# A change to a kernel

A Trainium2 kernel in raw Bass. Each change is traced through the code before it is run; then its result is given, and at the end why.

## The inputs

From the reference program:

~~~python
D_MODEL = 1024
BATCH = 1
SEQ = 256
DEPTH = 1
D_PLE = 256
HEAD_DIM = 64
ROPE_DIM = HEAD_DIM // 4
ROPE_THETA = 500000.0
N_HEADS_A = 8
N_HEADS_B = 8
WIDTH_A = N_HEADS_A * HEAD_DIM
WIDTH_B = N_HEADS_B * HEAD_DIM
N_IDX_HEADS = 8
IDX_DIM = 64
TOPK_MAX = 256
Q_BLOCK = 128
EPS = 1e-6
NEG = -1e30
SPLITS = (WIDTH_A, HEAD_DIM, HEAD_DIM, WIDTH_A,
          N_IDX_HEADS * IDX_DIM, IDX_DIM, N_IDX_HEADS,
          WIDTH_B, WIDTH_B, WIDTH_B, N_HEADS_B, WIDTH_B)
D_IN = sum(SPLITS)
DEPTH_2 = 2
N_MIXERS = 2
MEM_LEN = 256
MEM_HEADS = 4
MEM_WIDTH = MEM_HEADS * HEAD_DIM
TOK_WIDTH = D_MODEL - MEM_WIDTH
MOBA_HEADS = TOK_WIDTH // HEAD_DIM
MOBA_BLOCK = 256
MOBA_TOPK = 3
Q_CHUNK = 128
POOL_WINDOWS = (2, 4, 8, 16)
POOL_GROUPS = len(POOL_WINDOWS)
POOL_GROUP_WIDTH = TOK_WIDTH // POOL_GROUPS
D_FF = 4 * D_MODEL
ROPE_THETA_2 = 10000.0
NEG_2 = -1e30
N_POOL_LAYERS = (DEPTH_2 + 1) // 2
N_MOBA_LAYERS = DEPTH_2 // 2
_drawn_inputs = setup_inputs
def setup_inputs(seed=0):
    out = dict(first_inputs(seed))
    for name, value in second_inputs(seed + 1).items():
        if name != "x":
            out[name + "_2"] = value
    return out
def setup_inputs(seed=0):
    import zlib
    import numpy as np
    out = dict(_drawn_inputs(seed))
    spreads = {}
    factors = {'g_post': 4.299,
     'g_ple': 4.56,
     'g_mem_2': 8.0,
     'moba_q_gain_2': 8.0,
     'moba_k_gain_2': 8.0,
     'mem_q_gain_2': 8.0,
     'mem_k_gain_2': 8.0}
    for name, (base, spread) in spreads.items():
        noise = np.random.default_rng([zlib.crc32(name.encode()), seed]).standard_normal(out[name].shape)
        drawn = base * np.exp(spread * noise) if base else spread * noise
        out[name] = __import__('jax').numpy.asarray(drawn.astype(out[name].dtype))
    for name, factor in factors.items():
        out[name] = (out[name] * factor).astype(out[name].dtype)
    return out
~~~

## The kernel

This version passes the check below. Parts that the changes do not touch are left out, as marked.

~~~python
from contextlib import ExitStack
import numpy as np
import concourse.bass as bass
from concourse import mybir
ALU = mybir.AluOpType
ACT = mybir.ActivationFunctionType
AX = mybir.AxisListType
F32 = mybir.dt.float32
F32R = mybir.dt.float32r
BF16 = mybir.dt.bfloat16
P = 128
S = 256
# ... lines 13 to 18 left out
IN_BLOCKS = [(1152 + 440 * b, 440) for b in range(6)] + [(384 * b, 384) for b in range(3)]
NBLK_IN = len(IN_BLOCKS)
NBLK_LOOP = 4
CIN = IN_BLOCKS[0][1]
CB = 512
UNIT = 4 * CB
# ... lines 25 to 33 left out
GW = TOKW // 4
GC = GW // 2
# ... lines 36 to 39 left out
RAW_IN = 4
RING = 4
# ... lines 42 to 51 left out
U_FF0 = U_OUT0 + 4
U_MOBA0 = U_FF0 + 4 * FF
# ... lines 54 to 114 left out
G_H = 0
G_MERGED = G_H + 4
# ... lines 117 to 128 left out
GAIN_PRE, GAIN_MIX, GAIN_MEM, GAIN_MLP, GAIN_HEAD = 0, 8, 24, 40, 56
def build(nc, a, out):
    with ExitStack() as ctx:
        def sb(name, shape, dt=F32):
            return ctx.enter_context(nc.sbuf_tensor(name, shape, dt))
        def sem(name):
            return ctx.enter_context(nc.semaphore(name))
        raw = sb("raw", [P, RAW, UNIT])
        w_hi = sb("w_hi", [P, RING, UNIT], F32R)
# ... lines 138 to 141 left out
        a_hi, a_lo = a_both[:, :, 0, :], a_both[:, :, 1, :]
# ... lines 143 to 146 left out
        qk = sb("qk", [P, 2, S])
        k_shared = sb("k_shared", [P, S])
# ... lines 149 to 175 left out
        lower_banks = [ctx.enter_context(nc.psum_tensor(f"bank{i}", [P, 512], F32)) for i in range(4)]
        upper_banks = ctx.enter_context(nc.psum_tensor("bank4", [P, 4, 512], F32))
        bank = [b[:, :] for b in lower_banks] + [upper_banks[:, i, :] for i in range(4)]
        b_t, b_io, b_tr = bank[2], bank[3], bank[6:8]
        b_hid = bank[4:8]
        def bank_mixed(q, t):
            return (bank[t], bank[4 + 2 * t])[q]
        def group_bank(g):
            if g - G_MLP0 in (2, 3) or g - G_MLP1 in (2, 3):
                return bank[g % 2]
            if G_TOK0 <= g < G_MLP0:
                return bank[5 + (g - G_TOK0) % 2]
            return bank[4 + g] if g < 4 else b_tr[g % 2]
# ... lines 189 to 200 left out
        landing = [raw[:, 0, :], raw[:, 1, :], m[:, 0:UNIT], m[:, UNIT:2 * UNIT]]
# ... lines 202 to 213 left out
        hidden = tok[:, 0, :].rearrange("p (k n) -> p k n", k=4)
        raw_landed = [sem(f"raw_landed{i}") for i in range(RAW_IN)]
        hi_ready, lo_ready, unit_used = sem("hi_ready"), sem("lo_ready"), sem("unit_used")
        free_a, free_v = sem("banks_free_a"), sem("banks_free_v")
        tr_ready, tr_hi, tr_lo = sem("tr_ready"), sem("tr_hi"), sem("tr_lo")
        x_landed, const_landed, mem_landed, p_landed, bc_landed = (sem(n) for n in (
            "x_landed", "const_landed", "mem_landed", "p_landed", "bc_landed"))
        pool_landed, x_again, out_landed = sem("pool_landed"), sem("x_again"), sem("out_landed")
        consts_made, gains_tr, gains_made = sem("consts_made"), sem("gains_tr"), sem("gains_made")
        sq_done, rstd_done = sem("sq_done"), sem("rstd_done")
        qk_tr, qk_cp, gate_tr, gate_th, gate_cp = (sem(n) for n in ("qk_tr", "qk_cp", "gate_tr", "gate_th", "gate_cp"))
        idx_acc, sel_made, zeros_made, v_made = sem("idx_acc"), sem("sel_made"), sem("zeros_made"), sem("v_made")
        rope_idx, rope_dsa = sem("rope_idx"), sem("rope_dsa")
        f_abs, f_ln, f_log, c_ready, c_made = sem("f_abs"), sem("f_ln"), sem("f_log"), sem("c_ready"), sem("c_made")
        s_ready, max_done, exp_done, p_ready, pt_ready, pt_cp_a, pt_cp_v, pv_done = (sem(n) for n in (
            "s_ready", "max_done", "exp_done", "p_ready", "pt_ready", "pt_cp_a", "pt_cp_v", "pv_done"))
        pair_tmp, pair_hi, pair_lo = sem("pair_tmp"), sem("pair_hi"), sem("pair_lo")
        memk_made, memq_made, moba_made = sem("memk_made"), sem("memq_made"), sem("moba_made")
# ... lines 232 to 237 stand in the diff
        d_ready, y_ready, y_made = sem("d_ready"), sem("y_ready"), sem("y_made")
        ff_up = sem("ff_up")
        ff_part, ff_sum = sem("ff_part"), sem("ff_sum")
        ff_sq, ff_hi, ff_lo, rstd_sq = sem("ff_sq"), sem("ff_hi"), sem("ff_lo"), sem("rstd_sq")
        head_sum, ident_made, head_sq = sem("head_sum"), sem("ident_made"), sem("head_sq")
        act_chain, vec_chain, pool_chain = sem("act_chain"), sem("vec_chain"), sem("pool_chain")
        class Linker:
            def __init__(self, eng, chain):
                self.eng, self.chain, self.n = eng, chain, 0
            def step(self):
                self.n += 1
                return self.chain, 1
            def wait(self):
                self.eng.wait_ge(self.chain, self.n)
            def __call__(self, ins):
                ins.then_inc(*self.step())
                self.wait()
        def pair_cols(pr):
# ... lines 256 to 280 left out
        def k_of(n):
            return k_shared[:, :] if kind_of(n) in ("idx", "dsa") else qk[:, 1, :]
# ... lines 283 to 288 left out
        def out_of(n):
            return bank[5 if n == RUN2[0] else 7][:, 0:S]
        def second_keys(n):
            return b_io[:, 0:2 * width0(n)], slice(2 * S, 2 * S + 2 * width0(n))
# ... lines 293 to 296 left out
        def unit_source(u):
            def cut(w, half_, c, n=CB):
                return w.rearrange("(k p) n -> p k n", p=P)[:, 4 * half_:4 * half_ + 4, c * n:c * n + n]
            if u < U_MERGE:
                c, n = IN_BLOCKS[u // 2]
                return a["w_in"][0].rearrange("(k p) n -> p k n", p=P)[:, 4 * (u % 2):4 * (u % 2) + 4, c:c + n]
            if U_MERGE <= u < U_BR:
                return cut(a["w_merge"][0], u % 2, (u - U_MERGE) // 2)
            if U_BR <= u < U_WO:
                return cut(a["w_branch_b" if u < U_BR + 2 else "w_branch_a"][0], 0, (u - U_BR) % 2)
            if U_WO <= u < U_KV1:
                return cut(a["w_out"][0], (u - U_WO) % 2, (u - U_WO) // 2)
            if u == U_PLE:
                return a["w_ple"][0].rearrange("(k p) n -> p k n", p=P)
            if U_GATE <= u < U_KV0:
                return cut(a["w_ple_gate"][0], (u - U_GATE) % 2, (u - U_GATE) // 2)
            if U_KV0 <= u < U_POOL:
                return cut(a["w_mem_kv_2"][0], u - U_KV0, 0)
            if U_POOL <= u < U_OUT0:
                return cut(a["w_in_pool_2"][0], (u - U_POOL) % 2, 1 - (u - U_POOL) // 2)
            if U_OUT0 <= u < U_FF0:
                return cut(a["w_out_2"][0], (u - U_OUT0) % 2, (u - U_OUT0) // 2)
            if U_MOBA0 <= u < U_OUT1:
                n = u - U_MOBA0
                i, j = MOBA_BLOCKS[n // 2]
                w = a["w_in_moba_2"][0].rearrange("(k p) (j n) -> p k j n", p=P, n=S)
                return w[:, 4 * (n % 2):4 * (n % 2) + 4, i:j + 1:j - i, :]
            if U_KV1 <= u < U_PLE:
                return cut(a["w_mem_kv_2"][1], u - U_KV1, 0)
            if U_OUT1 <= u < U_FF1:
                kts, c = OUT1_KTILES[(u - U_OUT1) // 2], (u - U_OUT1) % 2
                w = a["w_out_2"][1].rearrange("(k p) n -> p k n", p=P)
                return [w[:, kt:kt + 2, c * CB:c * CB + CB] for kt in kts[::2]]
            base, lay = (U_FF0, 0) if u < U_MOBA0 else (U_FF1, 1)
            r = u - base
            if r < 2:
                return cut(a["w_ff1_2"][lay], r, 0)
            i, r = divmod(r - 2, 4)
            if r < 2 and i < FF - 1:
                return cut(a["w_ff1_2"][lay], r, i + 1)
            return a["w_ff2_2"][lay].rearrange("(i k p) n -> p i k n", p=P, k=4)[:, i, :, (r % 2) * CB:(r % 2) * CB + CB]
# ... lines 338 to 347 left out
        def unit_size(u):
            return 4 * IN_BLOCKS[u // 2][1] if u < U_MERGE else UNIT
        def normed_heads(what):
            if what.startswith("memk"):
                v = memkv[:, int(what[4]), :, 0:S]
            elif what.startswith("memq"):
# ... lines 354 to 357 left out
            return v.rearrange("p t (n d) -> p t n d", d=HD)
        block = ctx.enter_context(nc.Block())
        @block.sync
        def _(sp):
            def load(u, slot, src, n):
                ahead = RAW_IN if isinstance(u, int) and u < U_MERGE else RAW
                if not isinstance(u, int) or u >= ahead:
                    sp.wait_ge(lo_ready, u - ahead + 1)
                if isinstance(src, list):
                    for j, part in enumerate(src):
                        sp.dma_start(landing[slot][:, j * 2 * CB:(j + 1) * 2 * CB].rearrange("p (k n) -> p k n", k=2), part)\
                            .then_inc(raw_landed[slot], 16)
                elif len(src.shape) == 3:
                    sp.dma_start(landing[slot][:, 0:n].rearrange("p (k n) -> p k n", k=src.shape[1]), src)\
                        .then_inc(raw_landed[slot], 16)
                else:
                    dst = landing[slot][:, 0:n].rearrange("p (k j n) -> p k j n", k=src.shape[1], j=2)
                    for j in range(2):
                        sp.dma_start(dst[:, :, j, :], src[:, :, j, :]).then_inc(raw_landed[slot], 16)
# ... lines 377 to 394 stand in the diff
                load_plain(base, base + 2)
                with sp.Fori(0, FF - 1) as i:
                    for r in range(2):
                        load(base + 2 + 4 * i + r, (base + r) % RAW,
                             w1[:, 4 * r:4 * r + 4, bass.ds(i * CB + CB, CB)], UNIT)
                    for r in range(2):
# ... lines 401 to 407 stand in the diff
            sp.wait_ge(x_half, X_FF1 + 1)
            sp.dma_start(out[0].rearrange("(t p) n -> p t n", p=P)[:, :, 0:CB], x[:, :, 0:CB]).then_inc(out_landed, 16)
            for t in range(NT):
                sp.wait_ge(x_tile, t + 1)
                sp.dma_start(out[0, t * P:(t + 1) * P, CB:D], x[:, t, CB:D]).then_inc(out_landed, 16)
            sp.wait_ge(out_landed, 16 * (1 + NT))
        @block.gpsimd
        def _(gp):
            link = Linker(gp, pool_chain)
            small = [(gain_rows[0:16, :], a["g_mix_2"].rearrange("l (k p) -> (l k) p", p=P)),
                     (gain_rows[16:32, :], a["g_mem_2"].rearrange("l (k p) -> (l k) p", p=P)),
                     (gain_rows[32:48, :], a["g_mlp_2"].rearrange("l (k p) -> (l k) p", p=P)),
                     (mask[:], a["c_mask"]), (tri[:], a["c_tri"]),
                     (bias_f[:], a["b_forget"][0].partition_broadcast(P)),
                     (rope_a[:], a["c_rope_a"].rearrange("c (t p) n -> p c t n", p=P)),
                     (rope_m[:], a["c_rope_m"].rearrange("c (t p) n -> p c t n", p=P)),
                     (head_gain[:, 0, :], a["moba_q_gain_2"][0].partition_broadcast(P)),
                     (head_gain[:, 1, :], a["moba_k_gain_2"][0].partition_broadcast(P)),
                     *((gain_rows[48 + 2 * i:50 + 2 * i, h * HD:h * HD + HD], a[name])
# ... lines 427 to 429 left out
            def rstd(r, count, cols, eps):
                link(gp.tensor_scalar(stat[:, 1, r, 0:cols], stat[:, 0, r, 0:cols], 1.0 / count, eps, ALU.mult, ALU.add))
                gp.tensor_tensor(stat[:, 2, r, 0:cols], stat[:, 1, r, 0:cols], half[:, 0:cols], ALU.pow).then_inc(rstd_done, 1)
# ... lines 433 to 553 left out
        def _(act):
            def split(u, slot, land, n):
                act.wait_ge(raw_landed[land], 16 * landed(u))
                if u >= RING:
                    act.wait_ge(unit_used, u - RING + 2)
                g = gain_of_rows(u)
                if g is None:
                    act.activation(w_hi[:, slot, 0:n], landing[land][:, 0:n], ACT.Copy).then_inc(hi_ready, 1)
                    return
                for k in range(4):
                    w = slice(k * CB, k * CB + CB)
                    ins = act.activation(w_hi[:, slot, w], landing[land][:, w], ACT.Copy, scale=gain_cols[:, g + k:g + k + 1])
                ins.then_inc(hi_ready, 1)
            def unit(u):
                v = u + LOOK
                if v < N_UNITS:
                    split(v, v % RING, land_slot(v), unit_size(v))
            def group(g, dst, k, gain=None):
                act.wait_ge(tr_ready, g + 1)
                ps = group_bank(g)
                if gain is None:
                    act.activation(dst[:, k:k + 2, :], ps[:, :].rearrange("p (k n) -> p k n", k=2), ACT.Copy)\
                       .then_inc(tr_hi, 1)
                else:
                    act.activation(dst[:, k, :], ps[:, 0:S], ACT.Copy, scale=gain_cols[:, gain + k:gain + k + 1])
                    act.activation(dst[:, k + 1, :], ps[:, S:2 * S], ACT.Copy,
                                   scale=gain_cols[:, gain + k + 1:gain + k + 2]).then_inc(tr_hi, 1)
            def groups(g0, first, dst, gain=None):
                for q in range(first, first + 2):
                    group(g0 + q, dst, 2 * q, gain)
# ... lines 584 to 598 left out
            def scaled(dst, k, r, n=CB):
                act.wait_ge(rstd_done, r + 1)
                act.activation(dst, bank[pair_bank(k)][:, 0:n], ACT.Copy, scale=stat[:, 2, r, 0:1]).then_inc(free_a, 1)
            def evac(k):
# ... lines 603 to 606 left out
                if kind == "merge":
                    c = (k - B_MERGE) * CB
                    for t in range(NT):
                        ins = act.activation(m_sig[:, t, c:c + CB], bank[pair_bank(k) + t][:, :], ACT.Tanh,
# ... lines 611 to 667 left out
            def copy_qk(n):
                act.wait_ge(qk_tr, n + 1)
                if kind_of(n)[:3] == "mem":
                    g = GAIN_HEAD + int(kind_of(n)[3])
                    act.activation(qk[:, 0, :], b_io[:, 0:S], ACT.Copy, scale=gain_cols[:, g:g + 1])
                    ins = act.activation(qk[:, 1, :], b_io[:, S:2 * S], ACT.Copy)
                elif own_k(n) and kind_of(n) in ("fox", "moba"):
                    ins = act.activation(qk[:, :, :], b_io[:, :].rearrange("p (q n) -> p q n", q=2), ACT.Copy)
                else:
                    if n == 0:
                        act.wait_ge(zeros_made, 1)
                    ins = act.activation(qk[:, 0, :], b_io[:, 0:S], ACT.Copy)
                    if own_k(n):
                        ins = act.activation(k_of(n), b_io[:, S:2 * S], ACT.Copy)
# ... lines 682 to 703 left out
            def out_hi(n):
                pr = n - N_IDX
                if pr < N_GATES:
                    act.wait_ge(pair_tmp, pr + 1)
                    act.activation(b_hi[:, pair_ktile(pr), :], gated[:], ACT.Copy).then_inc(pair_hi, 1)
                    return
                act.wait_ge(pv_done, pr + 1)
                act.activation(b_hi[:, pair_ktile(pr), :], out_of(n), ACT.Copy).then_inc(pair_hi, 1)
# ... lines 712 to 716 left out
            def copy_pt(n):
                act.wait_ge(pt_ready, n - N_IDX + 1)
                act.activation(probT[:, 0:2 * S], b_t[:, :], ACT.Copy).then_inc(pt_cp_a, 1)
# ... lines 720 to 734 left out
                if n == 0:
                    act.wait_ge(f_abs, 1)
                    act.activation(fgt[:, 2], fgt[:, 1], ACT.Exp).then_inc(act_chain, 1)
                    act.wait_ge(act_chain, 1)
                    act.activation(fgt[:, 3], fgt[:, 2], ACT.Ln, bias=1.0).then_inc(f_ln, 1)
                if n == 2:
                    act.activation(nmx[:, 0, 0, :], fgt[:, 1, 0, 0:2], ACT.Exp)
                if n - 1 in run and n - 1 >= N_IDX:
                    copy_pt(n - 1)
                late_unit(n)
            act.dma_start(ident[:], a["c_ident"]).then_inc(early_landed, 16)
            act.dma_start(pre_rows, a["g_pre"][0].rearrange("(k p) -> k p", p=P)).then_inc(pre_landed, 16)
            act.sem_inc(free_a, 2)
            act.wait_ge(early_landed, 16)
            act.activation(ident_b[:], ident[:], ACT.Copy).then_inc(ident_made, 1)
            act.wait_ge(gains_made, 1)
            act.wait_ge(half_landed, 16)
            for k in range(2):
# ... lines 753 to 762 stand in the diff
            with act.Fori(0, NBLK_LOOP // 2) as i:
                for j in range(4):
                    c = j + LOOK
                    act.wait_ge(raw_landed[c % RAW_IN], (i + (c // RAW_IN + 1)) * 16)
                    act.wait_ge(unit_used, i * 4 + (c - RING + 2))
                    act.activation(w_hi[:, c % RING, 0:4 * CIN], landing[c % RAW_IN][:, 0:4 * CIN], ACT.Copy)\
                       .then_inc(hi_ready, 1)
                    if j % 2:
                        act.wait_ge(unit_used, i * 4 + (j + 2))
                        act.activation(proj[:, bass.ds((i * 2 + j // 2) * CIN + IN_BLOCKS[0][0], CIN)],
                                       bank[2 * (j // 2)][:, 0:CIN], ACT.Copy, scale=stat[:, 2, 0, 0:1]).then_inc(free_a, 1)
            dense(2 * NBLK_LOOP, NBLK_LOOP, RUN1[0])
            act.wait_ge(half_rstd, 1)
            for n in steps_of(RUN1):
                step(RUN1, n)
            unit(U_BR + 2)
            unit(U_BR + 3)
            groups(G_MERGED, 0, a_hi)
# ... lines 781 to 784 left out
            squares_half(2, 0, [bank[pair_bank(B_WO) + t][:, :] for t in range(NT)])
# ... lines 786 to 792 left out
            squares_half(2, 1, [bank[pair_bank(B_WO + 1) + t][:, :] for t in range(NT)])
            unit(U_KV1)
            group(G_P, a_hi, 6)
# ... lines 796 to 800 left out
            for c in range(2):
                act.wait_ge(ple_block, c + 1)
                for t in range(NT):
                    ins = act.activation(e_tok[:, t, c * CB:c * CB + CB], bank[pair_bank(B_PLE + c) + t][:, :], ACT.Copy)
                ins.then_inc(free_a, 1)
            def gate_half(c):
                for t in range(NT):
                    ins = act.activation(m_hi[:, t, c * CB:c * CB + CB], bank[pair_bank(B_GATE + c) + t][:, :], ACT.Tanh,
# ... lines 809 to 829 left out
            def mlp(base, lay, r, gx, gain):
                def hidden_part(used, ups, free):
                    if free is not None:
                        act.wait_ge(ff_lo, free)
                    for f in range(4):
# ... lines 835 to 838 left out
                        act.activation(hidden[:, f, :], b_hid[f][:, S:2 * S], ACT.Copy).then_inc(ff_part, 1)
                def hidden_hi(n, used, k=0):
                    act.wait_ge(ff_sq, n)
                    act.wait_ge(unit_used, used)
                    act.activation(b_hi[:, k:k + 4, :], hidden, ACT.Copy).then_inc(ff_hi, 1)
# ... lines 844 to 848 left out
                def chunk(i, peeled):
                    for r_ in range(4):
# ... lines 851 to 853 left out
                        else:
                            act.wait_ge(raw_landed[(base + c) % RAW], (i * 2 + landed(base + c)) * 16)
                            act.wait_ge(unit_used, i * 4 + (base + c - RING + 2))
                            act.activation(w_hi[:, (base + c) % RING, :], raw[:, (base + c) % RAW, :], ACT.Copy)\
                               .then_inc(hi_ready, 1)
# ... lines 859 to 874 left out
            def copy_d(q):
                act.wait_ge(d_ready, 2 * q + 1)
                act.activation(dT[:, 2 * q:2 * q + 2, 0, :], bank[0][0:GC, :].rearrange("p (g n) -> p g n", g=2), ACT.Copy)\
# ... lines 878 to 892 left out
            group(G_TOK0, b_hi, 0)
            out_hi(second)
            group(G_TOK0 + 1, b_hi, 2)
            unit(U_OUT0)
            group(G_TOK0 + 2, b_hi, 4)
# ... lines 898 to 901 left out
            mlp(U_FF0, 0, 5, G_MLP0, GAIN_MLP)
# ... lines 903 to 924 left out
        def _(dve):
            link = Linker(dve, vec_chain)
            def unit(u):
                v = u + LOOK
                if v < N_UNITS:
                    split(v)
            def split(v):
                n = unit_size(v)
                dve.wait_ge(hi_ready, v + 1)
                g = gain_of_rows(v)
                if g is not None:
                    for k in range(4):
                        w = slice(k * CB, k * CB + CB)
                        ins = dve.scalar_tensor_tensor(w_lo[:, v % RING, w], landing[land_slot(v)][:, w],
                                                       gain_cols[:, g + k:g + k + 1], w_hi[:, v % RING, w].bitcast(F32),
                                                       ALU.mult, ALU.subtract)
                    ins.then_inc(lo_ready, 1)
                    return
                dve.tensor_tensor(w_lo[:, v % RING, 0:n], landing[land_slot(v)][:, 0:n],
                                  w_hi[:, v % RING, 0:n].bitcast(F32), ALU.subtract).then_inc(lo_ready, 1)
            def group(g, hi, lo, k, gain=None):
                dve.wait_ge(tr_hi, g + 1)
                ps = group_bank(g)
                if gain is None:
                    dve.tensor_tensor(lo[:, k:k + 2, :], ps[:, :].rearrange("p (k n) -> p k n", k=2),
                                      hi[:, k:k + 2, :].bitcast(F32), ALU.subtract).then_inc(tr_lo, 1)
                else:
                    for q in range(2):
                        ins = dve.scalar_tensor_tensor(lo[:, k + q, :], ps[:, q * S:q * S + S],
                                                       gain_cols[:, gain + k + q:gain + k + q + 1],
                                                       hi[:, k + q, :].bitcast(F32), ALU.mult, ALU.subtract)
                    ins.then_inc(tr_lo, 1)
            def groups(g0, first, hi, lo, gain=None):
                for q in range(first, first + 2):
                    group(g0 + q, hi, lo, 2 * q, gain)
            def block_done(u):
                dve.wait_ge(unit_used, u + 2)
            def scaled(dst, k, r, n=CB):
                dve.wait_ge(rstd_done, r + 1)
                dve.tensor_scalar(dst, bank[pair_bank(k) + 1][:, 0:n], stat[:, 2, r, 1:2], None, ALU.mult)\
                   .then_inc(free_v, 1)
            def evac(k):
# ... lines 967 to 970 left out
                if kind == "brb":
                    dve.wait_ge(free_a, freed(B_MERGE + 3, "a"))
                    c = D + (k - B_BR) * CB
                    for t in range(NT):
                        g = m_sig[:, t, c:c + CB]
                        ins = dve.scalar_tensor_tensor(g, g, 1.0, bank[pair_bank(k) + t][:, :], ALU.add, ALU.mult)
# ... lines 977 to 1025 left out
            def add_half(c, b, r=None):
                for t in range(NT):
                    xs = x[:, t, c * CB:c * CB + CB]
                    if r is None:
                        ins = dve.tensor_tensor(xs, xs, bank[b + t][:, :], ALU.add)
                    else:
                        ins = dve.scalar_tensor_tensor(xs, bank[b + t][:, :], stat[:, 3, r, t:t + 1], xs, ALU.mult, ALU.add)
# ... lines 1033 to 1185 left out
                dve.tensor_copy(gain_cols[:, 8:60], b_t[:, S:S + 52]).then_inc(*link.step())
                link(dve.tensor_scalar(c_rest, b_t[:, 0:S], -1.0 / SCALE, None, ALU.mult))
                dve.tensor_tensor(gain_cols[:, GAIN_HEAD:GAIN_HEAD + 2], gain_cols[:, GAIN_HEAD:GAIN_HEAD + 2],
                                  gain_cols[:, GAIN_HEAD + 2:GAIN_HEAD + 4], ALU.mult).then_inc(*link.step())
                link(dve.tensor_copy(c_b[:], c_rest))
                link(dve.tensor_tensor(c_rest, c_rest, c_b[:], ALU.subtract))
                link(dve.tensor_copy(c_next, c_rest))
                dve.tensor_copy(c_b[32:64], c_next[32:64])
                dve.tensor_tensor(c_b[64:P], c_rest[64:P], c_next[64:P], ALU.subtract).then_inc(c_made, 1)
            for zero in (qk, k_shared):
                ins = dve.memset(zero[:], 0.0)
            ins.then_inc(zeros_made, 1)
            dve.sem_inc(free_v, 2)
            dve.wait_ge(gains_tr, 1)
            dve.tensor_copy(gain_cols[:, 0:8], b_t[:, 0:8]).then_inc(gains_made, 1)
            dve.wait_ge(gains_made, 1)
            for q in range(2):
                dve.wait_ge(tr_ready, G_H + q + 1)
# ... lines 1204 to 1209 stand in the diff
            groups(G_H, 2, a_hi, a_lo, GAIN_PRE)
            split(1)
            split(2)
            dve.wait_ge(rstd_done, 1)
            with dve.Fori(0, NBLK_LOOP // 2) as i:
                for j in range(4):
                    c = j + LOOK
                    dve.wait_ge(hi_ready, i * 4 + (c + 1))
                    dve.tensor_tensor(w_lo[:, c % RING, 0:4 * CIN], landing[c % RAW_IN][:, 0:4 * CIN],
                                      w_hi[:, c % RING, 0:4 * CIN].bitcast(F32), ALU.subtract).then_inc(lo_ready, 1)
                    if j % 2:
                        dve.wait_ge(unit_used, i * 4 + (j + 2))
                        dve.tensor_scalar(proj[:, bass.ds((i * 2 + j // 2) * CIN + (DIN + IN_BLOCKS[0][0]), CIN)],
                                          bank[2 * (j // 2) + 1][:, 0:CIN], stat[:, 2, 0, 1:2], None, ALU.mult)\
                           .then_inc(free_v, 1)
            dense(2 * NBLK_LOOP, NBLK_LOOP)
            dve.wait_ge(free_a, freed(NBLK_LOOP, "a"))
            dve.wait_ge(free_v, freed(NBLK_LOOP, "v"))
# ... lines 1228 to 1230 left out
            for c in range(2):
                cols = slice(c * CB, c * CB + CB)
# ... lines 1233 to 1239 left out
                for t in range(NT):
                    ins = dve.scalar_tensor_tensor(tok[:, t, cols], m_sig[:, t, cols], 1.0,
                                                   bank[pair_bank(B_BR + 2 + c) + t][:, :], ALU.add, ALU.mult)
                ins.then_inc(free_v, 1)
                dve.wait_ge(free_v, freed(B_BR + 2 + c, "v"))
                dve.tensor_tensor(tok[:, :, cols], tok[:, :, cols], m_sig[:, :, D + c * CB:D + c * CB + CB], ALU.add)\
# ... lines 1246 to 1254 left out
            group(G_P, a_hi, a_lo, 6)
            dve.wait_ge(rstd_done, 3)
            dve.wait_ge(x_again, 16)
            for c in range(2):
                cols = slice(c * CB, c * CB + CB)
                for t in range(NT):
                    ins = dve.scalar_tensor_tensor(m_hi[:, t, cols], bank[pair_bank(B_WO + c) + t][:, :],
                                                   stat[:, 2, 2, t:t + 1], gain_bc[:, cols], ALU.mult, ALU.mult)
                ins.then_inc(free_v, 1)
                dve.wait_ge(free_v, freed(B_WO + c, "v"))
                dve.tensor_tensor(x[:, :, cols], x[:, :, cols], m_hi[:, :, cols], ALU.add).then_inc(x_post, 1)
            def gated_half(c):
                cols = slice(c * CB, c * CB + CB)
                dve.wait_ge(free_a, freed(B_GATE + c, "a"))
                dve.scalar_tensor_tensor(e_tok[:, :, cols], m_hi[:, :, cols], 1.0, e_tok[:, :, cols], ALU.add, ALU.mult)\
# ... lines 1270 to 1289 left out
            for c in range(2):
                cols = slice(c * CB, c * CB + CB)
                for t in range(NT):
                    ins = dve.scalar_tensor_tensor(x[:, t, cols], tok[:, t, cols], stat[:, 2, 3, t:t + 1], x[:, t, cols],
# ... lines 1294 to 1301 left out
            def mlp(base, lay, gx, gain):
# ... lines 1303 to 1318 left out
                def chunk(i, peeled):
                    for r in range(4):
# ... lines 1321 to 1323 left out
                        else:
                            dve.wait_ge(hi_ready, i * 4 + (base + c + 1))
                            dve.tensor_tensor(w_lo[:, (base + c) % RING, :], raw[:, (base + c) % RAW, :],
                                              w_hi[:, (base + c) % RING, :].bitcast(F32), ALU.subtract).then_inc(lo_ready, 1)
# ... lines 1328 to 1356 left out
            def copy_d(q):
                dve.wait_ge(d_ready, 2 * q + 2)
                dve.tensor_copy(dT[:, 2 * q:2 * q + 2, 1, :], bank[1][0:GC, :].rearrange("p (g n) -> p g n", g=2))\
                   .then_inc(d_copied_v, 1)
            def scale_mixed(q):
                cols = slice(q * 2 * GW, q * 2 * GW + 2 * GW)
                dve.wait_ge(y_ready, q + 1)
                for t in range(NT):
                    ins = dve.tensor_tensor(tok[:, t, cols], bank_mixed(q, t)[:, 0:2 * GW], gain_bc[:, cols], ALU.mult)
# ... lines 1366 to 1382 left out
            group(G_TOK0, b_hi, b_lo, 0)
            scale_mixed(1)
            out_lo(second)
            group(G_TOK0 + 1, b_hi, b_lo, 2)
            group(G_TOK0 + 2, b_hi, b_lo, 4)
            out_projection(U_OUT0, B_OUT0, G_MLP0, GAIN_MLP)
            mlp(U_FF0, 0, G_MLP0, GAIN_MLP)
# ... lines 1390 to 1410 left out
            for t in range(NT):
                dve.wait_ge(tile_done, t + 1)
                xs = x[:, t, CB:D]
                dve.scalar_tensor_tensor(xs, bank[2 + t][:, :], stat[:, 3, 7, t:t + 1], xs, ALU.mult, ALU.add)\
                   .then_inc(x_tile, 1)
        @block.tensor
        def _(pe):
            def product(u, slot, hi, lo, k0, banks, first, last, n=CB, kts=4, col=0, used=True, mid=(), ks=None):
                pe.wait_ge(lo_ready, u + 1)
                pitch = n if kts == 4 else D
                for k in ks or range(kts):
                    if k in mid:
                        mid[k]()
                    w = slice(k * pitch + col, k * pitch + col + n)
                    kt = k0[k] if isinstance(k0, tuple) else k0 + k
                    for t in range(NT):
                        ts = slice(t * P, t * P + P)
                        for q, (xa, wa) in enumerate(((hi, w_hi), (hi, w_lo), (lo, w_hi))):
                            ins = pe.matmul(banks[t][:, 0:n], xa[:, kt, ts], wa[:, slot, w],
                                            start=first and k == 0 and q == 0, stop=last and k == kts - 1 and q == 2)
                if used and (ks is None or kts - 1 in ks):
                    ins.then_inc(unit_used, 1)
                return ins
            def product_by_tiles(u, hi, lo, k0, banks):
                pe.wait_ge(lo_ready, u + 1)
                for t in range(NT):
                    ts = slice(t * P, t * P + P)
                    for k in range(4):
                        w = slice(k * CB, k * CB + CB)
                        for q, (xa, wa) in enumerate(((hi, w_hi), (hi, w_lo), (lo, w_hi))):
                            ins = pe.matmul(banks[t][:, :], xa[:, k0 + k, ts], wa[:, u % RING, w],
                                            start=False, stop=k == 3 and q == 2)
                    ins.then_inc(tile_done, 1)
            def product_by_terms(u, hi, lo, k0, banks, n):
# ... lines 1445 to 1453 stand in the diff
                                            start=k0 + k + q == 0, stop=k0 + k == D // P - 1 and q == 2)
                    return ins
                if u == 0:
                    term(0, (0, 1))
# ... lines 1458 to 1471 stand in the diff
                term(2, range(4)).then_inc(unit_used, 1)
            def blocks_read(k):
                pe.wait_ge(free_a, freed(k, "a"))
                pe.wait_ge(free_v, freed(k, "v"))
            def banks_free(k):
                before = [j for j in range(k) if pair_bank(j) == pair_bank(k)]
                blocks_read(before[-1] if before else -1)
            def banks_of(k):
                return bank[pair_bank(k):pair_bank(k) + 2]
            def dense(u0, k, hi, lo, mids=((), ())):
                banks_free(k)
                n = IN_BLOCKS[k][1] if BLOCKS[k] == "in" else CB
                for r in range(2):
                    product(u0 + r, (u0 + r) % RING, hi, lo, 4 * r, banks_of(k), r == 0, r == 1, n, mid=mids[r])
            def group(g, src, k):
                if g >= 4:
                    pe.wait_ge(tr_lo, g - 1)
                ps = group_bank(g)
                for kk in range(2):
                    for t in range(NT):
                        ins = pe.transpose(ps[:, kk * S + t * P:kk * S + t * P + P],
                                           src[:, t, (k + kk) * P:(k + kk) * P + P], ident[:])
                ins.then_inc(tr_ready, 1)
            def groups(g0, src, q, ready, count):
                def work():
                    pe.wait_ge(ready, count)
                    group(g0 + (0 if g0 == G_P else q), src, 2 * q if g0 != G_P else 0)
                return work
# ... lines 1500 to 1512 left out
            def qk_parts(n):
# ... lines 1514 to 1530 left out
                cols = qk_cols(n)
                for i, what in enumerate(("q", "k") if own_k(n) else ("q",)):
                    for t in range(NT):
                        ins = pe.transpose(b_io[:, i * S + t * P:i * S + t * P + P], cols[what][:, t], ident[:])
# ... lines 1535 to 1546 left out
            def logits(n):
# ... lines 1548 to 1555 left out
                for t, w in keys:
                    for h in range(2):
                        rows = slice(HD * h, HD * h + HD)
                        ins = pe.matmul(logits_of(n)[:, h, t, 0:w], qk[rows, 0, t * P:t * P + P], k_of(n)[rows, 0:w],
# ... lines 1560 to 1599 left out
            def values(n):
# ... lines 1601 to 1612 left out
                for t, c in ((0, 0), (1, S - w0)):
                    for h in range(2):
                        rows = slice(HD * h, HD * h + HD)
# ... lines 1616 to 1635 left out
            def step(run, n):
# ... lines 1637 to 1651 left out
                elif gate_at(n) is not None:
# ... lines 1653 to 1656 left out
                    pe.wait_ge(f_log, 1)
                    pe.matmul(b_t[:, 0:S], f_rep[:, 0], tri[:], start=True, stop=False)
                    pe.matmul(b_t[:, P:S], f_rep[:, 1], tri[:, 0:P], start=False, stop=True)
                    pe.transpose(b_t[:, S:S + 52], gain_rows, ident[0:52, 0:52]).then_inc(c_ready, 1)
                if n - 1 in run and n - 1 >= N_IDX:
                    transposes(n - 1)
            def last_step(n):
                logits(n)
                late = n + 1 in LATE_PARTS
                if n + 1 in RUN3 and not late:
                    qk_parts(n + 1)
                (fill_,) = fill_of(n)
                if n - 2 in RUN3:
                    values(n - 2)
                    transposes(n - 1)
                    one_fill(fill_, {2: lambda: qk_parts(n + 1)} if late else ())
                elif n - 1 in RUN3:
                    one_fill(fill_, {1: lambda: transposes(n - 1), 3: lambda: qk_parts(n + 1)})
                else:
# ... lines 1676 to 1688 stand in the diff
                    pe.wait_ge(free_a, i * 2 + (r + 1))
                    pe.wait_ge(free_v, i * 2 + (r + 1))
                    for half_ in range(2):
                        j = 2 * r + half_
                        if j < by_terms:
                            product_by_terms(j, a_hi, a_lo, 4 * half_, bank[2 * r:2 * r + 2], CIN)
                        else:
                            product(i * 4 + j, j, a_hi, a_lo, 4 * half_, bank[2 * r:2 * r + 2], half_ == 0, half_ == 1, CIN)
            in_pair(0, 2)
            with pe.Fori(1, NBLK_LOOP // 2) as i:
                in_pair(i, 0)
            pe.wait_ge(const_landed, 16 * N_SMALL)
            dense(2 * NBLK_LOOP, NBLK_LOOP, a_hi, a_lo, ((), first_parts(RUN1[0], NBLK_LOOP - 1)))
            for n in steps_of(RUN1):
                step(RUN1, n)
            for c in range(2):
                k, u = B_BR + 2 + c, U_BR + 2 + c
                banks_free(k)
                product(u, u % RING, b_hi, b_lo, 0, banks_of(k), True, True,
# ... lines 1708 to 1727 left out
            def mlp(base, lay, gx, x_before, after):
                def up(u, half_, slot, mid=(), read=None):
# ... lines 1730 to 1734 left out
                    for k, f in order:
                        if k in mid and f == 0:
                            mid[k]()
                        w = slice(k * CB + f * P, k * CB + f * P + P)
# ... lines 1739 to 1742 left out
                        if kt < KT - 1:
                            pe.matmul(b_hid[f][:, :].rearrange("p (q n) -> p q n", q=2), w_hi[:, slot, w], both_,
                                      start=kt == 0, stop=False)
                        ins = pe.matmul(lo_, w_lo[:, slot, w], hi_, start=False, stop=False)
                        if kt == KT - 1:
                            ins = pe.matmul(b_hid[f][:, :].rearrange("p (q n) -> p q n", q=2), w_hi[:, slot, w], both_,
# ... lines 1749 to 1756 left out
                def chunk(i, first, last):
# ... lines 1758 to 1762 left out
                    for c in range(2):
                        if last and c and base == U_FF1:
                            product_by_tiles(N_UNITS - 1, b_hi, b_lo, 4, bank[2:4])
                            continue
                        u, slot = (base + 4 * FF - 2 + c, (base + 4 * FF - 2 + c) % RING) if last else (i * 4 + (base + 4 + c), s[2 + c])
                        product(u, slot, b_hi, b_lo, 4 if last else 0, bank[2 * c:2 * c + 2], first, last,
# ... lines 1769 to 1774 left out
            def pooled(q):
                for c in range(2):
                    if q:
                        pe.wait_ge(d_copied_v if c else d_copied_a, q)
                    for i in range(2):
                        g = 2 * q + i
                        cols = slice(g * GW + c * GC, g * GW + c * GC + GC)
                        out = bank[c][0:GC, i * S:i * S + S]
                        pe.matmul(out[:, 0:P + REACH], h_pool[:, 0, cols], band[:, 0, g, 0:P + REACH], start=True, stop=False)
                        for first, last in ((P, P + REACH), (P + REACH, S)):
                            ins = pe.matmul(out[:, first:last], h_pool[:, 1, cols], band[:, 1, g, first:last],
# ... lines 1786 to 1820 left out
            mlp(U_FF0, 0, G_MLP0, X_OUT0, lower(G_MIX1, x, x_half, X_FF0 + 1))
# ... lines 1822 to 1872 left out
~~~

## The check

Each version is built for the chip and then run in the instruction-level simulator with its race detector on. The run must end, and the outputs must be finite and agree with the reference within bounds. A version can fail by a data race, a semaphore race, a deadlock, NaN or inf, wrong values, a read of memory that it has not written, or a refusal by the build. The simulator fills memory that was never written with NaN and refuses most reads of bytes that still belong to an earlier tile.

## Change 1, to the kernel above

~~~diff
--- before.py
+++ after.py
@@ -232,6 +232,7 @@
         early_landed, half_rstd, x_half = sem("early_landed"), sem("half_rstd"), sem("x_half")
         half_landed, half_ready, pre_landed = sem("half_landed"), sem("half_ready"), sem("pre_landed")
         x_upper_landed, x_second_landed = sem("x_upper_landed"), sem("x_second_landed")
+        block_hi = sem("block_hi")
         tile_done, x_tile = sem("tile_done"), sem("x_tile")
         merged, x_post, z_made = sem("merged"), sem("x_post"), sem("z_made")
         ple_block, d_copied_a, d_copied_v = sem("ple_block"), sem("d_copied_a"), sem("d_copied_v")
@@ -377,18 +378,19 @@
             def load_plain(first, last):
                 for u in range(first, last):
                     load(u, land_slot(u), unit_source(u), unit_size(u))
-            def load_x(q, landed_):
-                cols = slice(q * 2 * P, q * 2 * P + 2 * P)
+            def load_x(q, n, landed_):
+                cols = slice(q * 2 * P, (q + n) * 2 * P)
                 sp.dma_start(x[:, :, cols], a["x"][0].rearrange("(t p) n -> p t n", p=P)[:, :, cols]).then_inc(landed_, 16)
-            def load_first(k, landed_):
-                sp.dma_start(landing[0][:, k * CIN:(k + 2) * CIN].rearrange("p (k n) -> p k n", k=2),
-                             unit_source(0)[:, k:k + 2, :]).then_inc(landed_, 16)
-            load_x(0, x_landed)
-            load_first(0, half_landed)
-            load_x(1, x_second_landed)
-            load_first(2, raw_landed[0])
-            load_x(2, x_upper_landed)
-            load_x(3, x_upper_landed)
+            def load_half(u, k, landed_):
+                sp.dma_start(landing[u][:, k * CIN:(k + 2) * CIN].rearrange("p (k n) -> p k n", k=2),
+                             unit_source(u)[:, k:k + 2, :]).then_inc(landed_, 16)
+            load_x(0, 1, x_landed)
+            load_half(0, 0, half_landed)
+            load_x(1, 1, x_second_landed)
+            load_half(0, 2, raw_landed[0])
+            load_x(2, 2, x_upper_landed)
+            load_half(1, 0, half_landed)
+            load_half(1, 2, raw_landed[1])
             def mlp(base, lay):
                 w1 = a["w_ff1_2"][lay].rearrange("(k p) n -> p k n", p=P)
                 w2 = a["w_ff2_2"][lay].rearrange("(i k p) n -> p i k n", p=P, k=4)
@@ -401,7 +403,7 @@
                         src = w2[:, bass.ds(i, 1), :, r * CB:r * CB + CB].rearrange("p i k n -> p (i k) n")
                         load(base + 4 + 4 * i + r, (base + r) % RAW, src, UNIT)
                 load_plain(base + 4 * FF - 2, base + 4 * FF)
-            load_plain(1, U_FF0)
+            load_plain(2, U_FF0)
             mlp(U_FF0, 0)
             load_plain(U_MOBA0, U_FF1)
             mlp(U_FF1, 1)
@@ -753,10 +755,15 @@
                 w = slice(k * CIN, k * CIN + CIN)
                 act.activation(w_hi[:, 0, w], landing[0][:, w], ACT.Copy).then_inc(half_ready, 1)
             act.wait_ge(raw_landed[0], 16)
-            act.activation(w_hi[:, 0, 2 * CIN:4 * CIN], landing[0][:, 2 * CIN:4 * CIN], ACT.Copy).then_inc(hi_ready, 1)
-            split(1, 1, 1, unit_size(1))
+            act.activation(w_hi[:, 0, 2 * CIN:3 * CIN], landing[0][:, 2 * CIN:3 * CIN], ACT.Copy).then_inc(half_ready, 1)
+            act.activation(w_hi[:, 0, 3 * CIN:4 * CIN], landing[0][:, 3 * CIN:4 * CIN], ACT.Copy).then_inc(hi_ready, 1)
+            act.wait_ge(half_landed, 32)
+            act.activation(w_hi[:, 1, 0:2 * CIN], landing[1][:, 0:2 * CIN], ACT.Copy).then_inc(half_ready, 1)
             act.wait_ge(tr_hi, 2)
-            groups(G_H, 2, a_hi, GAIN_PRE)
+            group(G_H + 2, a_hi, 4, GAIN_PRE)
+            act.wait_ge(raw_landed[1], 16)
+            act.activation(w_hi[:, 1, 2 * CIN:4 * CIN], landing[1][:, 2 * CIN:4 * CIN], ACT.Copy).then_inc(hi_ready, 1)
+            group(G_H + 3, a_hi, 6, GAIN_PRE)
             split(2, 2, 2, unit_size(2))
             squares(0, x, [tok[:, t] for t in range(NT)])
             act.wait_ge(rstd_done, 1)
@@ -1204,6 +1211,8 @@
                 for k in range(2):
                     ins = dve.tensor_scalar(a_hi[:, 2 * q + k, :], group_bank(G_H + q)[:, k * S:k * S + S],
                                             gain_cols[:, GAIN_PRE + 2 * q + k:GAIN_PRE + 2 * q + k + 1], None, ALU.mult)
+                    if q == 0 and k == 0:
+                        ins.then_inc(block_hi, 1)
                 ins.then_inc(tr_hi, 1)
                 group(G_H + q, a_hi, a_lo, 2 * q, GAIN_PRE)
             split(0)
@@ -1445,9 +1454,13 @@
                 def term(q, ks):
                     xa, wa = ((hi, w_hi), (lo, w_hi), (hi, w_lo))[q]
                     for k in ks:
+                        if u == 0 and q == 0:
+                            pe.wait_ge(*((half_ready, k + 1) if k < 3 else (hi_ready, 1)))
+                        if u == 1 and q == 0 and k % 2 == 0:
+                            pe.wait_ge(*((hi_ready, 2) if k else (half_ready, 4)))
                         if u == 0 and q == 0 and k < 2:
-                            pe.wait_ge(half_ready, k + 1)
-                        if q < 2 and k % 2 == 0:
+                            pe.wait_ge((block_hi, tr_hi)[k], 1)
+                        elif q < 2 and k % 2 == 0:
                             pe.wait_ge((tr_hi, tr_lo)[q], G_H + (k0 + k) // 2 + 1)
                         for t in range(NT):
                             ins = pe.matmul(banks[t][:, 0:n], xa[:, k0 + k, t * P:t * P + P], wa[:, u, k * n:k * n + n],
@@ -1458,14 +1471,12 @@
                     pe.wait_ge(x_second_landed, 16)
                     group(G_H + 1, x, 2)
                     term(1, (0, 1))
-                    pe.wait_ge(hi_ready, 1)
                     term(0, (2, 3))
                     term(1, (2, 3))
-                    pe.wait_ge(x_upper_landed, 16 * 2)
+                    pe.wait_ge(x_upper_landed, 16)
                     for g in range(2, 4):
                         group(G_H + g, x, 2 * g)
                 else:
-                    pe.wait_ge(hi_ready, u + 1)
                     term(0, range(4))
                     term(1, range(4))
                 pe.wait_ge(lo_ready, u + 1)
@@ -1676,13 +1687,16 @@
                     one_fill(fill_)
             pe.sem_inc(unit_used, 1)
             pe.wait_ge(zeros_made, 1)
+            def warm():
+                pe.matmul(bank[7][:, 0:S], qk[:, 0, 0:P], k_shared[:, :], start=True, stop=True)
             for _ in range(3):
-                pe.matmul(bank[7][:, 0:S], qk[:, 0, 0:P], k_shared[:, :], start=True, stop=True)
+                warm()
             pe.wait_ge(early_landed, 16)
             pe.wait_ge(pre_landed, 16)
             pe.transpose(b_t[:, 0:8], pre_rows, ident[0:8, 0:8]).then_inc(gains_tr, 1)
             pe.wait_ge(x_landed, 16)
             group(G_H, x, 0)
+            warm()
             pe.wait_ge(gains_made, 1)
             def in_pair(i, by_terms):
                 for r in range(2):
~~~

### Trace

1. Hunks in diff order.
 - Semaphore `block_hi` is added.
 - SP: `load_x` takes a width. `load_first` becomes `load_half(u, k, landed_)`. The DMA list becomes x0, unit 0 first half, x1, unit 0 second half, x2+x3 as one, then unit 1 in two halves (`half_landed`, `raw_landed[1]`). `load_plain` starts at 2.
 - ACT: the second half of unit 0 splits into two copies (`half_ready`, `hi_ready`). Unit 1 splits into two copies (`half_ready`, `hi_ready`). `groups(G_H, 2, ...)` becomes two `group` calls.
 - DVE: `block_hi` is incremented by the q=0, k=0 scaling.
 - PE: waits inside `term` change. Two `hi_ready` waits go, and `x_upper_landed` is waited for at 16.
 - PE: `warm()` is a function and runs once more after `group(G_H, x, 0)`.

2. `load_x(2, 2, x_upper_landed)`: cols are slice(512, 1024), so one DMA covers what two did. It adds 16 in total, and PE waits for 16 before groups 2 and 3, which read columns 512 to 1023. x0 is 0:256 and x1 is 256:512. The sizes match.

3. Unit 1 bytes. `load_half(1, 0)` fills `landing[1]` columns 0:880 and `load_half(1, 2)` fills 880:1760, since CIN = 440. `unit_source(1)` is a [P, 4, 440] view, so the slices 0:2 and 2:4 are in range. `load_plain(2, U_FF0)` continues with slot 2. One DMA of 16 reaches `raw_landed[1]` for unit 1, as the former whole load gave, so later counts on that slot keep their values. The destination is empty at the start, so no reuse wait is lost.

4. PE `term` for u = 0, q = 0.
 - k = 0 waits `half_ready` 1 and `block_hi` 1. k = 1 waits `half_ready` 2 and `tr_hi` 1. k = 2 waits `half_ready` 3 and `tr_hi` 2. k = 3 waits `hi_ready` 1.
 - ACT increments `half_ready` twice in the k loop, a third time for 2*CIN:3*CIN, and `hi_ready` for the last quarter.
 - `block_hi` is on the DVE write of `a_hi[:, 0, :]`. `tr_hi` 1 is on the write of `a_hi[:, 1, :]`.
 - Does term(1, (0, 1)) read w_hi before it is made? The term(0) waits for k = 0, 1 stand ahead of it on PE, and q = 1 still waits `tr_lo` through the elif. Each operand is covered.

5. PE `term` for u = 1, k0 = 4. At k = 0 it waits `half_ready` 4 and `tr_hi` 3. At k = 2 it waits `hi_ready` 2 and `tr_hi` 4. ACT issues the fourth `half_ready`, then `group(G_H + 2)`, then `hi_ready` 2, then `group(G_H + 3)`. Could that form a cycle? ACT group 2 needs `tr_ready` 3, which PE gives at the end of unit 0's branch before lo_ready 1. DVE's `split(0)` needs only `hi_ready` 1. ACT's `tr_hi` 2 wait is met by DVE's q = 0 and q = 1 work, which needs PE groups 0 and 1. No cycle appears.

6. DVE `split(1)` waits `hi_ready` 2 and reads all of `landing[1]` and `w_hi[:, 1]`. ACT waits `half_landed` 32 and `raw_landed[1]` 16 before that increment, and ScalarE is a strict FIFO, so both copies are behind it. That is covered.

7. `warm()` writes `bank[7][:, 0:S]` from `qk` and `k_shared`, zeroed before `zeros_made`, which PE already awaited. bank[7] is next the target of `group(G_H + 3)` on the same engine. At that moment DVE reads bank[4] (group 0) and bank 2 (`b_t`), so no bank is shared. ACT's first write to `qk` waits `qk_tr`, given by later PE work. The extra matmul closes.

8. `half_landed` now has two producers. The SP lines are `load_half(0, 0, half_landed)` and, later, `load_half(1, 0, half_landed)`, each `.then_inc(landed_, 16)`. SP executes no wait between them: the code between is `load_x(1, ...)`, `load_half(0, 2, raw_landed[0])` and `load_x(2, 2, ...)`, all plain starts. ACT has `act.wait_ge(half_landed, 16)` before copying `landing[0]` columns 0:880, and `act.wait_ge(half_landed, 32)` for unit 1.
 Can the value 16 be reached by anything other than the first DMA's 16? Both DMAs can be in flight together. The Trainium skill's DMA page says each participating engine posts its own +1, that engines finish independently, and that two in-flight DMAs sharing one semaphore let a wait for the first pass on the second's early completions. For instance 15 from the first DMA plus 1 from the second gives 16, with the sixteenth engine's share of unit 0 still missing.

9. Does anything order the second DMA after ACT's first wait? Its start depends on no ACT, DVE or PE semaphore, because `load_half` contains no `wait_ge`. Being issued on the same SP queue is no closure, since the same page says completion is not FIFO per issuing engine. The 32 wait is sound, being the full total. The 16 wait is not: it is an intermediate value with both increments possible.
 The contrast with the earlier version is direct. There `half_landed` had a single DMA, so 16 was its full total.

10. Do other shared counters show the same shape? `raw_landed[0]` receives unit 0's second half and later unit 4, but unit 4's load waits `lo_ready` 1, which follows ACT's wait for the first 16. `raw_landed[1]` and unit 5 stand likewise behind `lo_ready` 2. `half_ready` is incremented by ACT alone, in order. Only `half_landed` lacks such a wait.

11. Ranking. The `half_landed` wait at 16 is structural: no schedule constraint removes it, and a detector of waits that different increments can meet should report it. Stale bytes read from `landing[0]` would be a timing-dependent consequence. Deadlock, refusal and wrong values found no support. The forecast is a semaphore race on `half_landed`, with the remaining doubt being whether the detector treats DMAs of one queue as ordered.

Verdict before the run: it fails with a semaphore race (chance of passing: 14 in 100).

### Result

The version failed with a semaphore race.

~~~text
SemaphoreRace: Activation (I-552) waits for semaphore $158 half_landed >= 16, which can be met by SP (I-53) (incremented it to 16) and also by SP (I-57) (incremented it to 32): on hardware the wait may pass after either.
~~~

## Trying a fix

Steps 8 and 9 found it: Activation's wait for `half_landed >= 16` can be met by I-53, `load_half(0, 0, half_landed)`, or with help from I-57, `load_half(1, 0, half_landed)`. A separate semaphore for unit 1 repairs this without delaying its load.

~~~diff
--- before.py
+++ after.py
@@ -233,5 +233,5 @@
         half_landed, half_ready, pre_landed = sem("half_landed"), sem("half_ready"), sem("pre_landed")
         x_upper_landed, x_second_landed = sem("x_upper_landed"), sem("x_second_landed")
-        block_hi = sem("block_hi")
+        block_hi, block_landed = sem("block_hi"), sem("block_landed")
         tile_done, x_tile = sem("tile_done"), sem("x_tile")
         merged, x_post, z_made = sem("merged"), sem("x_post"), sem("z_made")
@@ -390,5 +390,5 @@
             load_half(0, 2, raw_landed[0])
             load_x(2, 2, x_upper_landed)
-            load_half(1, 0, half_landed)
+            load_half(1, 0, block_landed)
             load_half(1, 2, raw_landed[1])
             def mlp(base, lay):
@@ -758,5 +758,5 @@
             act.activation(w_hi[:, 0, 2 * CIN:3 * CIN], landing[0][:, 2 * CIN:3 * CIN], ACT.Copy).then_inc(half_ready, 1)
             act.activation(w_hi[:, 0, 3 * CIN:4 * CIN], landing[0][:, 3 * CIN:4 * CIN], ACT.Copy).then_inc(hi_ready, 1)
-            act.wait_ge(half_landed, 32)
+            act.wait_ge(block_landed, 16)
             act.activation(w_hi[:, 1, 0:2 * CIN], landing[1][:, 0:2 * CIN], ACT.Copy).then_inc(half_ready, 1)
             act.wait_ge(tr_hi, 2)
~~~

Each of `half_landed` and `block_landed` then has one DMA, and each wait for 16 is for its full total. The order of the loads and copies stays as the change set it. The patch costs one more semaphore, which should fit. The remaining risk is a second fault hidden by the first, perhaps in the new waits of `term`, but their producers are ordered. A pass is likely. Chance of passing: 86 in 100.

The patched version passed the check.

The run confirms that the race on `half_landed` is gone and that no second fault stood behind it in the check; the patched version was not run on a chip. The patch cures the fault: each wait for 16 now counts one DMA alone. It adds no wait between the loads and gives up no part of the change; it costs one more semaphore. Another mend, not run, would be an SP wait for `half_ready` 1 before `load_half(1, 0, half_landed)`. ACT raises `half_ready` after its wait for 16, so the second DMA would be ordered after that wait, but SP would then hold back this load and those behind it.

## Why change 1 failed

The deciding rule is from the Trainium skill's DMA page: engines finish independently, so a semaphore shared by two DMAs in flight can satisfy a wait for the first one early. Where DMAs share a semaphore, an uncounted increment is safe only when ordered after the wait or after the counted increments; here it was neither. Before the change one DMA alone incremented `half_landed`.

By that page a chip could be harmed too: ACT could copy bytes of `landing[0]` that unit 0's first half had not yet filled. That outcome was not run.

The trace in hindsight. The forecast was right, by the real cause. Steps 8 and 9 decided it, and the example of 15 plus 1 recounts correctly.

Step 10 leans on `land_slot`, whose lines are left out, when it pairs unit 4 with `raw_landed[0]` and unit 5 with `raw_landed[1]`. The patched version passed with those lines as they were, so the check found no such race there.

The result settles the doubt of step 11: issue on one SP queue did not count as ordering for the checker.

To carry over. When a change adds an increment to a semaphore, check for each wait below the new total whether every increment that it does not count is ordered after the wait or after the increments that it counts. For DMAs, issue order on one queue gives neither.
